# A change to a kernel

A Trainium2 kernel in Tile. Each change is traced through the code before it is run; then its result is given, and at the end why.

## The inputs

From the reference program:

~~~python
D_MODEL = 1024
BATCH = 1
SEQ = 256
DEPTH = 2
CHUNK = 64
Q_BLOCK = 128
NORM_EPS = 1e-6
POOL_WIDTH = D_MODEL // 4
POOL_GROUPS = 4
POOL_GROUP_DIM = POOL_WIDTH // POOL_GROUPS
POOL_WINDOWS = (2, 4, 8, 16)
CONV_WIDTH = D_MODEL // 4
CONV_K = 3
SGU_WIDTH = D_MODEL // 4
SGU_GROUPS = 4
SGU_GROUP_DIM = SGU_WIDTH // SGU_GROUPS
SGU_SEG = 128
DIFF_HEADS = 4
DIFF_QK_DIM = 64
DIFF_V_DIM = 2 * DIFF_QK_DIM
ATTN_WIDTH = DIFF_HEADS * DIFF_V_DIM
REL_BUCKETS = 32
REL_MAX_DIST = 128
N_SOFTMAX_MAPS = 2 * DIFF_HEADS
N_BRANCH = 4
D_FF = 2816
N_EXPERTS = 8
TOP_K = 2
D_FF_EXPERT = 3584
N_DENSE = (DEPTH + 1) // 2
N_MOE = DEPTH // 2
OFF_POOL = 0
OFF_CONV = OFF_POOL + POOL_WIDTH
OFF_SGU = OFF_CONV + 3 * CONV_WIDTH
OFF_ATTN = OFF_SGU + 2 * SGU_WIDTH
OFF_GATE = OFF_ATTN + 3 * ATTN_WIDTH
IN_COLS = OFF_GATE + N_BRANCH * D_MODEL
kernel_name = "hybrid_pool_conv_sgu_diffattn_moe"
~~~

The reference program's inputs, by name, type and shape:

~~~text
x: float32 [1, 256, 1024]
rel_bias: float32 [32, 8]
norm1_g: float32 [2, 1024]
w_in: float32 [2, 1024, 7168]
pool_w: float32 [2, 4, 64, 64]
pool_scale: float32 [2, 256]
conv_w: float32 [2, 3, 256]
sgu_ln_g: float32 [2, 256]
sgu_w: float32 [2, 4, 128, 128]
sgu_b: float32 [2, 4, 128]
q_norm_g: float32 [2, 64]
k_norm_g: float32 [2, 64]
diff_lambda: float32 [2, 4, 64]
subln_g: float32 [2, 128]
w_branch_pool: float32 [2, 256, 1024]
w_branch_conv: float32 [2, 256, 1024]
w_branch_sgu: float32 [2, 256, 1024]
w_branch_attn: float32 [2, 512, 1024]
w_out: float32 [2, 1024, 1024]
norm2_g: float32 [2, 1024]
ffn_w_gate_up: float32 [1, 1024, 5632]
ffn_w_down: float32 [1, 2816, 1024]
router_w: float32 [1, 1024, 8]
moe_w_gate_up: float32 [1, 8, 1024, 7168]
moe_w_down: float32 [1, 8, 3584, 1024]
~~~

## The kernel

This version passes the check below. Parts that the changes do not touch are left out, as marked.

~~~python
import math
from contextlib import ExitStack
import numpy as np
import concourse.bass as bass
import concourse.tile as tile
from concourse import mybir
from concourse._compat import with_exitstack
F32 = mybir.dt.float32
F32R = mybir.dt.float32r
I32 = mybir.dt.int32
U32 = mybir.dt.uint32
AF = mybir.ActivationFunctionType
OP = mybir.AluOpType
AX = mybir.AxisListType
S = 256
D = 1024
KT = 8
HEADS = 4
OFF_POOL, OFF_CONV, OFF_SGU, OFF_ATTN, OFF_GATE = 0, 256, 1024, 1536, 3072
IN_COLS = 7168
D_FF = 2816
FE = 3584
NE = 8
EPS = 1e-6
NEG = -1e30
RAW_BUFS = 8
AHEAD = 4
HL_BUFS = 6
@with_exitstack
def trunk(ctx: ExitStack, tc: tile.TileContext, x, rel_bias, norm1_g, w_in, pool_w, pool_scale,
          conv_w, sgu_ln_g, sgu_w, sgu_b, q_norm_g, k_norm_g, diff_lambda, subln_g,
          w_branch_pool, w_branch_conv, w_branch_sgu, w_branch_attn, w_out, norm2_g,
          ffn_w_gate_up, ffn_w_down, router_w, moe_w_gate_up, moe_w_down,
          c_bucket, c_count, out):
    nc = tc.nc
    mm = nc.tensor.matmul
    V = nc.vector
    A = nc.scalar
    const = ctx.enter_context(tc.tile_pool(name="const", bufs=1))
    rawp = ctx.enter_context(tc.tile_pool(name="raw", bufs=RAW_BUFS))
    hlp = ctx.enter_context(tc.tile_pool(name="hl", bufs=HL_BUFS))
    psm = ctx.enter_context(tc.tile_pool(name="psm", bufs=4, space=bass.MemoryType.PSUM))
    dram = ctx.enter_context(tc.tile_pool(name="scratch", bufs=1, space=bass.MemoryType.DRAM))
    ctx.enter_context(tc.manual_schedule())
    def cols(w, c0):
        return (w[:, c0:c0 + 256].rearrange("(k p) c -> p k c", p=128), (8, 256))
    def rows(w, r0):
        return (w[r0:r0 + 256, :].rearrange("(k p) c -> p k c", p=128), (2, 1024))
    def wide(w, half, c0):
        return (w[half * 512:half * 512 + 512, c0:c0 + 512].rearrange("(k p) c -> p k c", p=128), (4, 512))
    blocks = []
    for l in range(2):
        def gates(b):
            return [cols(w_in[l], OFF_GATE + b * D + 256 * i) for i in range(4)]
        def projection(w):
            return [rows(w[l], 256 * i) for i in range(w.shape[1] // 256)]
        blocks += [cols(w_in[l], OFF_ATTN + 256 * i) for i in range(6)]
        blocks += [cols(w_in[l], OFF_POOL + 256 * i) for i in range(4)]
        blocks += projection(w_branch_pool) + gates(0)
        blocks += [cols(w_in[l], OFF_SGU + 256 * i) for i in range(2)]
        blocks += projection(w_branch_conv) + gates(1)
        blocks += projection(w_branch_sgu) + gates(2)
        blocks += projection(w_branch_attn) + gates(3)
        blocks += projection(w_out)
        if l == 0:
            n = D_FF // 256
            for j in range(n + 1):
                if j < n:
                    blocks += [cols(ffn_w_gate_up[0], 256 * j), cols(ffn_w_gate_up[0], D_FF + 256 * j)]
                if j:
                    blocks += [rows(ffn_w_down[0], 256 * (j - 1))]
    GE = FE // 512
    NG = NE * GE
    def expert_blocks():
        for i in range(NG + 1):
            if i < NG:
                e, j = divmod(i, GE)
                for c0 in (512 * j, FE + 512 * j):
                    blocks.extend([wide(moe_w_gate_up[0, e], 0, c0), wide(moe_w_gate_up[0, e], 1, c0)])
            if i:
                e, j = divmod(i - 1, GE)
                blocks.extend([rows(moe_w_down[0, e], 512 * j), rows(moe_w_down[0, e], 512 * j + 256)])
    expert_blocks()
    pos = {"prep": 0, "use": 0}
    ready = {}
    raw = {}
    fetched = set()
    def fetch(u):
        i, half = divmod(u, 2)
        if u in fetched:
            return
        src, (a, c) = blocks[i]
        hs = slice(half * a // 2, (half + 1) * a // 2)
        if half == 0:
            raw[i] = rawp.tile([128, a, c], F32, tag="raw", name="raw")
        if i < 2 or i >= len(blocks) - 4:
            fetched.add(u)
            nc.sync.dma_start(raw[i][:, hs], src[:, hs])
        else:
            fetched.update((u, u + 1))
            nc.sync.dma_start(raw[i], src)
    def prep(u):
        fetch(u)
        i, half = divmod(u, 2)
        a, c = blocks[i][1]
        t = raw[i][:, half * a // 2:(half + 1) * a // 2]
        h = hlp.tile([128, a // 2, c], F32R, tag="h", name="wh")
        lo = hlp.tile([128, a // 2, c], F32R, tag="l", name="wl")
        A.copy(h, t)
        V.tensor_sub(lo, t, h.bitcast(F32))
        ready[u] = (h, lo)
    def prep_to(u):
        while pos["prep"] <= u:
            prep(pos["prep"])
            pos["prep"] += 1
    def nxt():
        u = pos["use"]
        pos["use"] += 1
        prep_to(min(u + AHEAD, 2 * len(blocks) - 1))
        return ready.pop(u)
    def mm3(o, lh, ll, rh, rl, start, stop):
        mm(o, lh, rh, start=start, stop=False, skip_group_check=True)
        mm(o, lh, rl, start=False, stop=False, skip_group_check=True)
        mm(o, ll, rh, start=False, stop=stop, skip_group_check=True)
    loaded = {"set": None}
    TANH_SETS = ("exp_and_others", "gelu_and_others", "silu_and_others")
    def act_set(*names):
        if loaded["set"] not in names:
            A.preload_act_table_set(names[0])
            loaded["set"] = names[0]
    LN_EXP = "natural_log_exp_and_others"
    psa = {}
    def bank(tag="mm"):
        return (psm if tag == "mm" else psa["p"]).tile([128, 512], F32, tag=tag, name=tag)
    vrow = const.tile([128, 128], F32, name="vrow")
    nc.gpsimd.memset(vrow, 0.0)
    A.dma_start(vrow[0:16], norm1_g.rearrange("l (k p) -> (l k) p", p=128))
    act_set(LN_EXP)
    def vector_rows():
        A.dma_start(vrow[16:32], norm2_g.rearrange("l (k p) -> (l k) p", p=128))
        A.dma_start(vrow[32:36], pool_scale.rearrange("l (k p) -> (l k) p", p=128))
        A.dma_start(vrow[36:48], conv_w.rearrange("l j (k p) -> (l j k) p", p=128))
        A.dma_start(vrow[48:50], subln_g)
        for h in range(2):
            A.dma_start(vrow[50:52, h * 64:h * 64 + 64], q_norm_g)
            A.dma_start(vrow[52:54, h * 64:h * 64 + 64], k_norm_g)
    jp = const.tile([128, 128], F32, name="jp")
    nc.gpsimd.iota(jp, pattern=[[1, 128]], base=0, channel_multiplier=-1,
                   allow_small_or_imprecise_dtypes=True)
    ident = const.tile([128, 128], F32, name="ident")
    V.tensor_scalar(ident, jp, 0.0, None, op0=OP.is_equal)
    ones = const.tile([128, 128], F32, name="ones")
    V.memset(ones, 1.0)
    hT = const.tile([128, KT, S], F32, tag="h", name="hT")
    cv = const.tile([128, 128], F32, name="cv")
    g2c = cv[:, 24:32]
    dense = ExitStack()
    dw = dense.enter_context(tc.tile_pool(name="dense", bufs=1))
    psa["p"] = dense.enter_context(tc.tile_pool(name="psa", bufs=4, space=bass.MemoryType.PSUM))
    xt = dw.tile([128, 2, D], F32, tag="merged", name="xt")
    x2 = x[0].rearrange("(i p) d -> p i d", p=128)
    for i in range(2):
        nc.sync.dma_start(xt[:, :, i * 512:i * 512 + 512], x2[:, :, i * 512:i * 512 + 512])
        fetch(i)
    oneh = dw.tile([32, 384], F32, tag="at", name="oneh")
    nc.gpsimd.dma_start(oneh, c_bucket)
    rbt = dw.tile([32, 8], F32, name="rbt")
    nc.gpsimd.dma_start(rbt, rel_bias)
    flip = dw.tile([128, 128], F32, name="flip")
    jq = dw.tile([128, 128], F32, tag="e", name="jq")
    nc.gpsimd.iota(jq, pattern=[[1, 128]], base=-127, channel_multiplier=1,
                   allow_small_or_imprecise_dtypes=True)
    V.tensor_scalar(flip, jq, 0.0, None, op0=OP.is_equal)
    pair = const.tile([128, 2], F32, name="pair")
    V.memset(pair, 0.0)
    V.memset(pair[0:64, 0:1], 1.0)
    V.memset(pair[64:128, 1:2], 1.0)
    count = const.tile([128, 2, 16], F32, name="count")
    xh = const.tile([128, KT, S], F32R, tag="xh", name="xh")
    xl = const.tile([128, KT, S], F32R, tag="xl", name="xl")
    rb = dw.tile([128, S], F32, name="rb")
    def bc2(t):
        return t[:, None, :].to_broadcast([128, 2, S])
    def v2(ps):
        return ps.rearrange("p (n t) -> p n t", n=2)
    def newton(r, r0, v, t):
        V.scalar_tensor_tensor(t, v, -0.5, r0, op0=OP.mult, op1=OP.mult)
        V.tensor_mul(t, t, r0)
        V.scalar_tensor_tensor(r, t, 1.5, r0, op0=OP.add, op1=OP.mult)
    def rs_begin(name, ss, n, r2=None):
        shape = list(ss.shape)
        v = dw.tile(shape, F32, tag=f"rs_{name}_v", name=f"rs_{name}_v")
        y = dw.tile(shape, F32, tag=f"rs_{name}_y", name=f"rs_{name}_y")
        t = dw.tile(shape, F32, tag=f"rs_{name}_t", name=f"rs_{name}_t")
        r = dw.tile(shape, F32, tag=f"rs_{name}_r", name=f"rs_{name}_r")
        if r2 is None:
            V.tensor_scalar(v, ss, 1.0 / n, EPS, op0=OP.mult, op1=OP.add)
        else:
            V.tensor_mul(v, ss, r2)
            V.tensor_scalar(v, v, 1.0 / n, EPS, op0=OP.mult, op1=OP.add)
        act_set(LN_EXP)
        A.activation(y, v, AF.Ln)
        A.activation(y, y, AF.Exp, scale=-0.5)
        return r, y, v, t
    def rs_end(rs):
        newton(*rs)
        return rs[0]
    def work(i, pad=0):
        return dw.tile([128, 2, S + pad], F32, tag=f"w{i}", name=f"w{i}")
    sqs = {}
    def norm_in(b, g):
        for k in (2 * b, 2 * b + 1):
            A.activation(xh[:, k], hT[:, k], AF.Copy, scale=g[:, k:k + 1])
            V.scalar_tensor_tensor(xl[:, k], hT[:, k], g[:, k:k + 1], xh[:, k].bitcast(F32),
                                   op0=OP.mult, op1=OP.subtract)
    def norm_sq():
        for b in range(4):
            sqs[b] = work(b)
            A.activation(sqs[b], hT[:, 2 * b:2 * b + 2], AF.Square)
            if b % 2:
                V.tensor_add(sqs[b], sqs[b], sqs[b - 1])
        V.tensor_add(sqs[3], sqs[3], sqs[1])
    nr = {}
    def norm_a():
        ps = bank()
        for i in range(2):
            for n in range(2):
                mm(ps[:, i:i + 1], sqs[3][:, n, i * 128:i * 128 + 128], ones[:, 0:1], start=(n == 0), stop=(n == 1))
        nr["rs"] = rs_begin("n", ps[:, 0:2], D)
        nr["tok"] = rs_end(nr["rs"])
    def norm_b():
        ps = bank()
        for i in range(2):
            nc.tensor.transpose(ps[:, i * 128:i * 128 + 128], nr["tok"][:, i:i + 1].to_broadcast([128, 128]), ident)
        V.tensor_copy(rb, ps[:, 0:S])
    def cm_block(ps):
        for half in range(2):
            h, lo = nxt()
            for kk in range(4):
                k = half * 4 + kk
                for n in range(2):
                    c = slice(n * 128, n * 128 + 128)
                    mm3(ps[:, n * S:n * S + S], h[:, kk, c], lo[:, kk, c], xh[:, k], xl[:, k],
                        k == 0 and n == 0, k == KT - 1)
    def tm_block(ps):
        for half in range(2):
            h, lo = nxt()
            for kk in range(4):
                k = half * 4 + kk
                for i in range(2):
                    t = slice(i * 128, i * 128 + 128)
                    mm3(ps[:, i * S:i * S + S], xh[:, k, t], xl[:, k, t], h[:, kk], lo[:, kk],
                        k == 0 and i == 0, k == KT - 1)
    def row_block(accs, yh, yl, k0, first, last, hook=None):
        def part(b, k, w):
            for n in range(2):
                c = slice((2 * b + n) * 128, (2 * b + n + 1) * 128)
                mm3(accs[b][:, n * S:n * S + S], w[0][:, 0, c], w[1][:, 0, c], yh[:, k0 + k], yl[:, k0 + k],
                    first and n == 0 and k == 0, last and k == 1)
        w = [nxt(), nxt()]
        for b in range(4):
            for k in range(2):
                part(b, k, w[k])
            if hook:
                hook(b)
    xin = {}
    def x_flip(b):
        ps = xin[b] = bank("ac")
        for n in range(2):
            for i in range(2):
                nc.tensor.transpose(ps[:, n * S + i * 128:n * S + i * 128 + 128],
                                    xt[:, i, (2 * b + n) * 128:(2 * b + n + 1) * 128], ident)
    def x_split(b):
        for n in range(2):
            k = 2 * b + n
            src = xin[b][:, n * S:n * S + S]
            A.activation(xh[:, k], src, AF.Copy, scale=cv[:, k:k + 1])
            V.scalar_tensor_tensor(xl[:, k], src, cv[:, k:k + 1], xh[:, k].bitcast(F32),
                                   op0=OP.mult, op1=OP.subtract)
    def x_keep(b):
        A.copy(hT[:, 2 * b:2 * b + 2], v2(xin[b]))
    x_flip(0)
    ps = bank()
    nc.tensor.transpose(ps[:, 0:16], vrow[0:16], ident[0:16, 0:16])
    V.tensor_copy(cv[:, 0:16], ps[:, 0:16])
    vector_rows()
    x_flip(1)
    x_split(0)
    x_split(1)
    prep_to(0)
    x_flip(2)
    x_flip(3)
    bias = dw.tile([128, 8, 256], F32, name="bias")
    ps = bank()
    mm(ps[0:8, :384], rbt, oneh, start=True, stop=True)
    vb = dw.tile([8, 384], F32, tag="e", name="vb")
    A.copy(vb, ps[0:8, :384])
    relb = dram.tile([8, 384], F32, name="relb")
    nc.gpsimd.dma_start(relb, vb)
    x_split(2)
    x_split(3)
    prep_to(1)
    for b in range(4):
        x_keep(b)
    nc.gpsimd.dma_start(count, c_count)
    def bias_rows():
        t = dw.tile([128, 8, 256], F32, tag="merged", name="brev")
        nc.gpsimd.dma_start(t, bass.AP(tensor=relb.tensor, offset=relb.offset, ap=[[1, 128], [384, 8], [1, 256]]))
        return t
    def place_bias(p):
        def f():
            ps = bank()
            mm(ps, flip, brev["t"][:, 2 * p:2 * p + 2].rearrange("p m k -> p (m k)"), start=True, stop=True)
            A.copy(bias[:, 2 * p:2 * p + 2], ps.rearrange("p (m k) -> p m k", m=2))
            nc.gpsimd.memset(bias[0:64, 2 * p:2 * p + 2, 192:256], NEG)
        return f
    brev = {}
    def vector_columns():
        ps = bank()
        nc.tensor.transpose(ps[:, 0:128], vrow, ident)
        V.tensor_copy(cv[:, 16:128], ps[:, 16:128])
    def token_mix(l, done):
# ... lines 323 to 327 left out
        def loads():
            dl = dw.tile([128, 4, 64], F32, tag="g1", name="dl")
            nc.gpsimd.dma_start(dl, bass.AP(tensor=diff_lambda.tensor, offset=diff_lambda.offset + l * 256,
                                            ap=[[0, 128], [64, 4], [1, 64]]))
            sw = dw.tile([128, 4, 128], F32, tag="g0", name="sw")
            nc.gpsimd.dma_start(sw, sgu_w[l].rearrange("g p q -> p g q"))
            pw = dw.tile([128, 2, 128], F32, tag="at", name="pw")
            nc.gpsimd.memset(pw, 0.0)
            lg = dw.tile([128, 256], F32, name="lg")
            sb = dw.tile([128, 2, 128], F32, name="sb")
            for s in range(2):
                h = slice(s * 64, s * 64 + 64)
                nc.gpsimd.dma_start(pw[h, :, h], pool_w[l, s:4:2].rearrange("t c d -> c t d"))
                nc.gpsimd.dma_start(sb[h], bass.AP(tensor=sgu_b.tensor, offset=sgu_b.offset + (l * 4 + s) * 128,
                                                   ap=[[0, 64], [256, 2], [1, 128]]))
            nc.gpsimd.dma_start(lg, bass.AP(tensor=sgu_ln_g.tensor, offset=sgu_ln_g.offset + l * 256,
                                            ap=[[0, 128], [1, 256]]))
            small.update(pw=pw, sw=sw, lg=lg, sb=sb, dl=dl)
        def gains():
            qg = dw.tile([128, 1], F32, name="qg")
            V.tensor_scalar(qg, cv[:, 50 + l:51 + l], 0.125, None, op0=OP.mult)
            sg = dw.tile([128, 1], F32, name="sg")
            V.tensor_scalar(sg, cv[:, 48 + l:49 + l], 1.0 - lam_init, None, op0=OP.mult)
            small.update(qg=qg, sg=sg)
        def lam_value():
            dl = small["dl"]
            pr = dw.tile([128, 2, 64], F32, tag="ysh", name="dlp")
            sm = dw.tile([128, 2], F32, name="dls")
            lam = dw.tile([128, 1], F32, name="lam")
            V.tensor_mul(pr, dl[:, 0:4:2], dl[:, 1:4:2])
            V.tensor_reduce(sm, pr, axis=AX.X, op=OP.add)
            act_set(LN_EXP, "exp_and_others")
            A.activation(sm, sm, AF.Exp)
            V.scalar_tensor_tensor(lam, sm[:, 0:1], lam_init, sm[:, 1:2], op0=OP.add, op1=OP.subtract)
            small.update(lam=lam)
        def sgu_weights():
            ps = bank()
            for g in range(4):
                nc.tensor.transpose(ps[:, g * 128:g * 128 + 128], small["sw"][:, g], ident)
            wt = dw.tile([128, 4, 128], F32, name="wt")
            V.tensor_copy(wt, ps.rearrange("p (g q) -> p g q", g=4))
            nc.gpsimd.affine_select(wt, wt, pattern=[[0, 4], [1, 128]], compare_op=OP.is_ge, fill=0.0,
                                    base=0, channel_multiplier=-1)
            small["wt"] = wt
        qk = [dw.tile([128, 4, S], F32, tag=n, name=n) for n in ("q", "k")]
        va = dw.tile([128, 2, 512], F32, name="va")
        qsq = {}
        def qk_evac(b):
            def f(ps):
                A.copy(qk[b // 2][:, 2 * (b % 2):2 * (b % 2) + 2], v2(ps))
                qsq[b] = work(b)
                A.activation(qsq[b], v2(ps), AF.Square)
            return f
        def qk_ss(w):
            def f():
                ps = bank()
                for t in range(4):
                    for i in range(2):
                        mm(ps[:, i * 8 + 2 * t:i * 8 + 2 * t + 2],
                           qsq[2 * w + t // 2][:, t % 2, i * 128:i * 128 + 128], pair, start=True, stop=True)
                r2 = dw.tile([128, 2], F32, name="r2")
                V.tensor_mul(r2, nr["tok"], nr["tok"])
                qsq["rs", w] = rs_begin("q", ps[:, 0:16].rearrange("p (i g) -> p i g", i=2), 64,
                                        r2[:, :, None].to_broadcast([128, 2, 8]))
            return f
        def qk_r(w):
            def f():
                r = rs_end(qsq["rs", w])
                V.tensor_mul(r, r, nr["tok"][:, :, None].to_broadcast([128, 2, 8]))
                x = qsq["r", w] = dw.tile([128, 2, 8, 64], F32, tag="ot", name="rx")
                for i in range(2):
                    A.copy(x[:, i], r[:, i, :, None].to_broadcast([128, 8, 64]))
            return f
        def qk_norm(w):
            def f():
                g = small["qg"] if w == 0 else cv[:, 52 + l:53 + l]
                r = qsq["r", w]
                for b in (2 * w, 2 * w + 1):
                    ps = bank()
                    for n in range(2):
                        t = 2 * (b - 2 * w) + n
                        for i in range(2):
                            nc.tensor.transpose(ps[:, n * S + i * 128:n * S + i * 128 + 128],
                                                r[:, i, 2 * t:2 * t + 2].rearrange("p g c -> p (g c)"), ident)
                    t = qk[w][:, 2 * (b % 2):2 * (b % 2) + 2]
                    V.scalar_tensor_tensor(t, t, g, v2(ps), op0=OP.mult, op1=OP.mult)
            return f
        def va_evac(b):
            def f(ps):
                for i in range(2):
                    A.activation(va[:, i, b * 256:b * 256 + 256], ps[:, i * S:i * S + S], AF.Copy,
                                 scale=nr["tok"][:, i:i + 1])
            return f
        att = {}
        halves = ((0, 256), (256, 384))
        def att_s(h, m):
            def f():
                if m == 0:
                    att[h] = (dw.tile([128, 2, 384], F32, tag="e", name="e"),
                              dw.tile([128, 2, 2], F32, tag="mx", name="mx", bufs=2),
                              dw.tile([128, 2, 2], F32, tag="sm", name="sm", bufs=2))
# ... lines 429 to 441 left out
        def att_d(h):
            def f():
                e, mx, sm = att[h]
                V.reciprocal(sm, sm)
                V.tensor_scalar(sm[:, 1], sm[:, 1], small["lam"], None, op0=OP.mult)
                for i, (a, z) in enumerate(halves):
                    V.tensor_scalar(e[:, 1, a:z], e[:, 1, a:z], sm[:, 1, i:i + 1], None, op0=OP.mult)
                for i, (a, z) in enumerate(halves):
                    V.scalar_tensor_tensor(e[:, 0, a:z], e[:, 0, a:z], sm[:, 0, i:i + 1], e[:, 1, a:z],
                                           op0=OP.mult, op1=OP.subtract)
                att[h] = e
            return f
        def att_t(h):
            def f():
                e = att[h]
                ps = bank()
                for j, c in enumerate((256, 0, 128)):
                    nc.tensor.transpose(ps[:, j * 128:j * 128 + 128], e[:, 0, c:c + 128], ident)
                at = dw.tile([128, 384], F32, tag="at", name="at")
                A.copy(at, ps[:, :384])
                att[h] = at
            return f
        def att_o(h):
            def f():
                if h == 0:
                    att["o"] = dw.tile([128, 4, S], F32, tag="ot", name="ot")
# ... lines 468 to 478 left out
        def att_ss(p):
            def f():
                ps = bank()
                for a in range(2):
                    for i in range(2):
                        mm(ps[:, 2 * a + i:2 * a + i + 1], att["sq"][:, a, i * 128:i * 128 + 128], ones[:, 0:1],
                           start=True, stop=True)
                att["rs"] = rs_begin("o", ps[:, 0:4], 128)
            return f
        def att_r():
            att["r"] = rs_end(att["rs"])
        def att_n(p):
            def f():
                ps = bank()
                for a in range(2):
                    for i in range(2):
                        nc.tensor.transpose(ps[:, a * S + i * 128:a * S + i * 128 + 128],
                                            att["r"][:, 2 * a + i:2 * a + i + 1].to_broadcast([128, 128]), ident)
                o = att["o"][:, 2 * p:2 * p + 2]
                V.scalar_tensor_tensor(o, o, small["sg"], v2(ps), op0=OP.mult, op1=OP.mult)
            return f
        def att_split(p):
            def f():
                if p == 0:
                    att["y"] = [dw.tile([128, 4, S], F32R, tag=n, name="yd" + n) for n in ("q", "k")]
                yd, ydl = att["y"]
                o, h = att["o"][:, 2 * p:2 * p + 2], yd[:, 2 * p:2 * p + 2]
                A.copy(h, o)
                V.tensor_sub(ydl[:, 2 * p:2 * p + 2], o, h.bitcast(F32))
            return f
        w = {}
        ys = {}
        def split(key, src):
            ys[key] = (dw.tile([128, 2, S], F32R, tag="ysh", name="ysh"),
                       dw.tile([128, 2, S], F32R, tag="ysl", name="ysl"))
            A.copy(ys[key][0], src)
            V.tensor_sub(ys[key][1], src, ys[key][0].bitcast(F32))
        def pool_evac(ps):
            for i, n in enumerate(("pa", "p2", "p4")):
                w[n] = work(i, 16)
                nc.gpsimd.memset(w[n][:, :, 0:16], 0.0)
            V.tensor_mul(w["pa"][:, :, 16:], v2(ps), bc2(rb))
        def pool_sums():
            e = 16 + S
            lo, hi = slice(0, 64), slice(64, 128)
            pa, p2, p4 = w["pa"], w["p2"], w["p4"]
            pd = w["pd"] = work(3)
            def take(part, t, src, win):
                V.tensor_mul(pd[part, t, 0:16], src[part, t, 16:32], count[part, t])
                V.scalar_tensor_tensor(pd[part, t, 16:], src[part, t, 32:], 1.0 / win, pa[part, t, 32:],
                                       op0=OP.mult, op1=OP.subtract)
# ... lines 530 to 536 left out
            take(hi, 1, p4, 16)
            V.tensor_sub(pd[:, :, 0:16], pd[:, :, 0:16], pa[:, :, 16:32])
        def pool_mix():
            ps = bank()
            for t in range(2):
                mm(ps[:, t * S:t * S + S], small["pw"][:, t], w["pd"][:, t], start=True, stop=True)
            for t in range(2):
                A.activation(w["pd"][:, t], ps[:, t * S:t * S + S], AF.Copy, scale=psc[:, t:t + 1])
        def conv_b(ps):
            w["cb"] = work(0)
            V.tensor_mul(w["cb"], v2(ps), bc2(rb))
        def conv_c(ps):
            w["cc"] = work(1)
            V.tensor_mul(w["cc"], v2(ps), bc2(rb))
        def conv_h(ps):
            cz = w["cz"] = work(2, 16)
            nc.gpsimd.memset(cz[:, :, 0:2], 0.0)
            V.tensor_mul(cz[:, :, 2:2 + S], v2(ps), bc2(rb))
            V.tensor_mul(cz[:, :, 2:2 + S], cz[:, :, 2:2 + S], w["cc"])
        def conv_mix():
            cc, cz = w["cc"], w["cz"]
            for t in range(2):
                V.tensor_scalar(cc[:, t], cz[:, t, 0:S], cw[:, t:t + 1], None, op0=OP.mult)
                V.scalar_tensor_tensor(cc[:, t], cz[:, t, 1:S + 1], cw[:, 2 + t:3 + t], cc[:, t],
                                       op0=OP.mult, op1=OP.add)
                V.scalar_tensor_tensor(cc[:, t], cz[:, t, 2:S + 2], cw[:, 4 + t:5 + t], cc[:, t],
                                       op0=OP.mult, op1=OP.add)
            V.tensor_mul(cc, cc, w["cb"])
        vs = dw.tile([128, 4, 2], F32, name="vs")
        def u_evac(ps):
            u = w["u"] = work(0)
            V.tensor_mul(u, v2(ps), bc2(rb))
            act_set("gelu_and_others")
            A.activation(u, u, AF.Gelu)
        def v_evac(ps):
            vn = w["vn"] = work(1)
            act_set("gelu_and_others")
            for i in range(2):
                A.activation(vn[:, i], ps[:, i * S:i * S + S], AF.Gelu, scale=nr["tok"][:, i:i + 1],
                             accum_out=vs[:, 0, i:i + 1])
        def v_norm():
            vn = w["vn"]
            V.tensor_scalar(vs[:, 0], vs[:, 0], 1.0 / 256, None, op0=OP.mult)
            s = work(2)
            for i in range(2):
                V.tensor_scalar(vn[:, i], vn[:, i], vs[:, 0, i:i + 1], None, op0=OP.subtract)
                A.activation(s[:, i], vn[:, i], AF.Square, accum_out=vs[:, 1, i:i + 1])
        def v_rs():
            w["rs"] = rs_begin("v", vs[:, 1], 256)
        def v_scale():
            vn, r = w["vn"], rs_end(w["rs"])
            for i in range(2):
                V.scalar_tensor_tensor(vn[:, i], vn[:, i], r[:, i:i + 1], small["lg"],
                                       op0=OP.mult, op1=OP.mult)
        def sgu_mix():
            vn, u = w["vn"], w["u"]
            ps = bank()
            for t in range(2):
                for s in range(2):
                    g = 2 * t + s
                    for n in range(2):
                        mm(ps[s * 64:s * 64 + 64, t * S + n * 128:t * S + n * 128 + 128],
                           vn[:, n, g * 64:g * 64 + 64], small["wt"][:, g], start=True, stop=True)
            sv = work(2)
            for t in range(2):
                V.tensor_add(sv[:, t].rearrange("p (n q) -> p n q", n=2),
# ... lines 603 to 605 left out
        acc = {}
        def project(yh, yl, n):
            acc["p"] = [bank("ac") for _ in range(4)]
            for j in range(n):
                row_block(acc["p"], yh, yl, 2 * j, j == 0, j == n - 1)
        def gate_evac(b, j):
            def f(ps):
                if b == 0 and j == 0:
                    acc["m"] = dw.tile([128, KT, S], F32, tag="merged", name="merged")
                g = acc["g"] = dw.tile([128, 2, S], F32, tag=f"g{j % 2}", name="gate")
                V.tensor_mul(g, v2(ps), bc2(rb))
                act_set(*TANH_SETS)
                A.activation(g, g, AF.Tanh, scale=0.5)
            return f
        def gate_merge(b, j):
            g = acc["g"]
            m = acc["m"][:, 2 * j:2 * j + 2]
            if b == 0:
                V.scalar_tensor_tensor(m, g, 1.0, v2(acc["p"][j]), op0=OP.add, op1=OP.mult)
            else:
                V.scalar_tensor_tensor(g, g, 1.0, v2(acc["p"][j]), op0=OP.add, op1=OP.mult)
                V.tensor_add(m, m, g)
        def merged_split(j):
            m = acc["m"][:, 2 * j:2 * j + 2]
            A.copy(xh[:, 2 * j:2 * j + 2], m)
            V.tensor_sub(xl[:, 2 * j:2 * j + 2], m, xh[:, 2 * j:2 * j + 2].bitcast(F32))
        side = {}
        def at(i, *fs):
            side.setdefault(i, []).extend(fs)
        at(2, qk_ss(0))
        at(3, qk_r(0))
        at(3, *((vector_columns, gains) if l == 0 else (gains,)))
        at(4, qk_norm(0), qk_ss(1))
        at(5, qk_r(1))
        at(7, lam_value)
        at(8, sgu_weights)
        at(6, qk_norm(1), pool_sums)
        at(8, pool_mix)
        at(9, lambda: split("a", w["pd"]))
        at(10, conv_mix)
        at(11, lambda: split("b", w["cc"]))
        at(16, v_norm)
        at(17, v_rs)
        at(18, v_scale)
        at(19, sgu_mix)
        at(20, lambda: split("c", w["u"]))
        if l == 0:
            for p in range(4):
# ... lines 654 to 657 left out
            at(i + 2, att_d(h))
            at(i + 3, att_t(h))
            at(i + 4, att_o(h))
        for p, i in enumerate((17, 23)):
            at(i, att_ss(p))
            at(i + 1, att_r)
            at(i + 2, att_n(p))
            at(i + 3, att_split(p))
        for i in side:
            side[i].sort(key=lambda f: 0 if "att_t" in f.__qualname__ else 1)
        n = 0
        def after():
            nonlocal n
            for f in side.pop(n, []):
                f()
            n += 1
        def block(f, kind=cm_block, first=(), last=()):
            ps = bank()
            kind(ps)
            for s in first:
                s()
            f(ps)
            after()
            for s in last:
                s()
        def gates(b):
            for j in range(4):
                block(gate_evac(b, j), first=[lambda: merged_split(0)] if b == 3 and j == 3 else (),
                      last=[lambda: gate_merge(b, j)])
        if l == 0:
            loads()
            brev["t"] = bias_rows()
            norm_sq()
        block(qk_evac(0), last=(norm_a, loads) if l else (norm_a,))
        block(qk_evac(1), last=(norm_b,))
        for b in range(2, 4):
            block(qk_evac(b))
        for b in range(2):
            block(va_evac(b), tm_block)
        for f in (pool_evac, conv_b, conv_c, conv_h):
            block(f)
        project(*ys["a"], 1)
        after()
        gates(0)
        block(u_evac)
        block(v_evac, tm_block)
        project(*ys["b"], 1)
        after()
        gates(1)
        project(*ys["c"], 1)
        after()
        gates(2)
        assert not side, side
        project(*att["y"], 2)
        gates(3)
        for j in range(1, 4):
            merged_split(j)
        accs = [bank() for _ in range(4)]
        for j in range(4):
            row_block(accs, xh, xl, 2 * j, j == 0, j == 3, residual(accs, 0.5, done) if j == 3 else None)
    def residual(accs, scale, done):
        def f(b):
            V.scalar_tensor_tensor(hT[:, 2 * b:2 * b + 2], v2(accs[b]), scale, hT[:, 2 * b:2 * b + 2],
                                   op0=OP.mult, op1=OP.add)
            done(b)
        return f
    def then_norm(g):
        def done(b):
            if b:
                norm_in(b - 1, g)
            if b == 3:
                norm_in(3, g)
                norm_sq()
        return done
    def ffn(done):
        n = D_FF // 256
        accs = [bank("ac") for _ in range(4)]
        act = {}
        for j in range(n + 1):
            if j < n:
                pg = bank()
                cm_block(pg)
                if j == 0:
                    norm_a()
                tg = work(j % 2)
                tu = work(2 + j % 2)
                act_set("silu_and_others")
                if j:
                    V.tensor_mul(tg, v2(pg), bc2(rb))
                    A.activation(tg, tg, AF.Silu)
                pu = bank()
                cm_block(pu)
                if j == 0:
                    norm_b()
                    V.tensor_mul(tg, v2(pg), bc2(rb))
                    A.activation(tg, tg, AF.Silu)
                V.tensor_mul(tu, v2(pu), bc2(rb))
                V.tensor_mul(tu, tu, tg)
                ah = dw.tile([128, 2, S], F32R, tag=f"g{j % 2}", name="ah")
                al = dw.tile([128, 2, S], F32R, tag=("ysh", "ysl")[j % 2], name="al")
                A.copy(ah, tu)
                V.tensor_sub(al, tu, ah.bitcast(F32))
                act[j] = (ah, al)
            if j:
                row_block(accs, *act.pop(j - 1), 0, j == 1, j == n, residual(accs, 1.0, done) if j == n else None)
    token_mix(0, then_norm(cv[:, 16:24]))
    ffn(then_norm(cv[:, 8:16]))
    moe = ctx.enter_context(ExitStack())
    rwg = const.tile([128, KT, NE], F32, name="rwg")
    nc.gpsimd.dma_start(rwg, router_w[0].rearrange("(k p) e -> p k e", p=128))
    V.tensor_mul(rwg, rwg, g2c[:, :, None].to_broadcast([128, KT, NE]))
    iota8 = const.tile([128, NE], F32, name="iota8")
    nc.gpsimd.iota(iota8, pattern=[[1, NE]], base=0, channel_multiplier=0, allow_small_or_imprecise_dtypes=True)
    tri = const.tile([128, 128], F32, name="tri")
    V.tensor_scalar(tri, jp, 0.0, None, op0=OP.is_gt)
    slots = const.tile([128, 128], F32, name="slots")
    nc.gpsimd.iota(slots, pattern=[[1, 128]], base=0, channel_multiplier=0, allow_small_or_imprecise_dtypes=True)
    ssq = const.tile([128, 2, 2], F32, name="ssq")
    th = const.tile([128, 2, D], F32R, tag="xh", name="th")
    tl = const.tile([128, 2, D], F32R, tag="xl", name="tl")
    tok = {}
    def logits(b):
        if b == 0:
            tok["l"] = bank("ac")
        for k in (2 * b, 2 * b + 1):
            for i in range(2):
                mm(tok["l"][:, i * 8:i * 8 + 8], hT[:, k, i * 128:i * 128 + 128], rwg[:, k],
                   start=(i == 0 and k == 0), stop=(k == KT - 1), skip_group_check=True)
    def to_tokens(half):
        for i in range(2):
            ps = tok[half, i] = bank("ac" if i + 2 * half < 3 else "mm")
            for j in range(4):
                nc.tensor.transpose(ps[:, j * 128:j * 128 + 128],
                                    hT[:, half * 4 + j, i * 128:i * 128 + 128], ident)
    def tok_hi(half, i):
        c = slice(half * 512, half * 512 + 512)
        A.copy(th[:, i, c], tok[half, i])
    def tok_lo(half, i):
        c = slice(half * 512, half * 512 + 512)
        V.tensor_sub(tl[:, i, c], tok[half, i], th[:, i, c].bitcast(F32))
    def tok_sq(half, i):
        s = dw.tile([128, 2, S], F32, tag=f"w{i}", name="tsq")
        A.activation(s.rearrange("p n t -> p (n t)"), tok[half, i], AF.Square, accum_out=ssq[:, half, i:i + 1])
    def routed(b):
        if b:
            logits(b - 1)
        if b == 2:
            to_tokens(0)
        if b == 3:
            for i in range(2):
                tok_hi(0, i)
                tok_lo(0, i)
# ... lines 810 to 812 left out
    lg = const.tile([128, 2, NE], F32, name="lg")
    V.tensor_copy(lg, tok["l"][:, 0:16].rearrange("p (i e) -> p i e", i=2))
    top = const.tile([128, 2, 8], F32, name="top")
    idx = const.tile([128, 2, 8], U32, name="idx")
    idf = const.tile([128, 2, 2], F32, name="idf")
    msk = const.tile([128, 2, 2, NE], F32, name="msk")
    M = const.tile([128, 2, NE], F32, name="M")
# ... lines 820 to 823 left out
    for i in range(2):
        V.tensor_tensor(msk[:, i], iota8[:, None, :].to_broadcast([128, 2, NE]),
                        idf[:, i, :, None].to_broadcast([128, 2, NE]), op=OP.is_equal)
    V.tensor_add(M, msk[:, :, 0], msk[:, :, 1])
    pp = bank()
# ... lines 829 to 834 left out
    posm = const.tile([128, 2, NE], F32, name="posm")
    V.tensor_scalar(posm, M, -4096.0, 4096.0, op0=OP.mult, op1=OP.add)
    V.tensor_add(posm, posm, pp[:, 0:16].rearrange("p (i e) -> p i e", i=2))
    for half in range(2):
        for i in range(2):
            tok_sq(half, i)
    dense.close()
    md = moe.enter_context(tc.tile_pool(name="moe", bufs=1, reuse_waits="tile"))
    psy = moe.enter_context(tc.tile_pool(name="psy", bufs=2, space=bass.MemoryType.PSUM))
    sel = {}
    def one_hot(p, src):
        s = md.tile([128, 2, 256], F32R, tag="sel", name="sel")
        for i in range(2):
            for a in range(2):
                V.tensor_scalar(s[:, i, a * 128:a * 128 + 128], slots, src[:, i, 2 * p + a:2 * p + a + 1], None,
                                op0=OP.is_equal)
        return s
    XH, XL = {}, {}
    def gather(p):
        s = sel[p]
        XH[p] = md.tile([128, KT, 256], F32R, tag="gxh", name="gxh", bufs=2)
        XL[p] = md.tile([128, KT, 256], F32R, tag="gxl", name="gxl", bufs=2)
        for kk in range(4):
            gather_part(p, kk)
    def gather_part(p, kk):
        s = sel[p]
        ps = bank()
        for n in range(2):
# ... lines 863 to 865 left out
            for i in range(2):
                mm(o, th[:, i, c], s[:, i], start=(n == 0 and i == 0), stop=False, skip_group_check=True)
                mm(o, tl[:, i, c], s[:, i], start=False, stop=(i == 1), skip_group_check=True)
        for n in range(2):
# ... lines 870 to 877 left out
    st = md.tile([128, 8, 2], F32, name="st")
    tab = md.tile([128, 2, NE, 2], F32, name="tab")
# ... lines 880 to 898 left out
    ST = {}
    def pair_meta(p):
        s = sel[p]
        sf = s.bitcast(F32)
        ps = psy.tile([128, 512], F32, tag="tr", name="tr")
        rw = md.tile([128, 2, 2], F32, tag="rw", name="rw", bufs=2)
# ... lines 905 to 909 left out
        ps = psy.tile([128, 512], F32, tag="tr", name="tr")
# ... lines 911 to 914 left out
        t = md.tile([128, 2, 256], F32R, tag="selt", name="selt", bufs=2)
# ... lines 916 to 919 left out
    most = md.tile([128, 1], F32, name="most")
    mosti = md.tile([128, 1], I32, name="mosti")
    def count_tokens():
        pc = psy.tile([128, 512], F32, tag="tr", name="tr")
        mm(pc[:, 0:8], ones, M[:, 0], start=True, stop=False)
        mm(pc[:, 0:8], ones, M[:, 1], start=False, stop=True)
        V.tensor_reduce(most, pc[:, 0:8], axis=AX.X, op=OP.max)
        V.tensor_copy(mosti, most)
    h2 = const.tile([128, 2, D], F32, tag="h", name="h2")
    acts = {}
    yacc = {}
    def up(e, meta=None):
# ... lines 932 to 934 left out
        def gate():
            tg = md.tile([128, 512], F32, tag="tg", name="tg")
            act_set("silu_and_others")
            A.activation(tg, res[0], AF.Silu, scale=slot_rw[e][:, 0:1])
            return tg
# ... lines 940 to 954 left out
        ta = md.tile([128, 512], F32, tag="ta", name="ta")
        V.scalar_tensor_tensor(ta, res[1], slot_rw[e][:, 0:1], tg, op0=OP.mult, op1=OP.mult)
        return ta
    def flip_act(ta):
        ps = psy.tile([128, 512], F32, tag="tr", name="tr")
        for j in range(4):
            nc.tensor.transpose(ps[:, j * 128:j * 128 + 128], ta[:, j * 128:j * 128 + 128], ident)
        ah = md.tile([128, 4, 128], F32R, tag="ah", name="ah", bufs=2)
        al = md.tile([128, 4, 128], F32R, tag="al", name="al", bufs=2)
        A.copy(ah, ps.rearrange("p (j t) -> p j t", j=4))
        V.tensor_sub(al, ps.rearrange("p (j t) -> p j t", j=4), ah.bitcast(F32))
        return ah, al
    def down(e, j, ah, al, mid):
        if j == 0:
            yacc[e] = [psy.tile([128, 512], F32, tag=f"y{n}", name="y", bufs=1) for n in range(2)]
        for f in range(4):
            h, lo = nxt()
            if f == 2:
                mid()
            for n in range(2):
                c = slice(n * 512, n * 512 + 512)
                mm3(yacc[e][n], ah[:, f], al[:, f], h[:, 0, c], lo[:, 0, c], j == 0 and f == 0,
                    j == GE - 1 and f == 3)
    YS = {}
    def y_out(e):
        w = slot_rw[e][:, 1:2]
        yh = md.tile([128, D], F32R, tag="yh", name="yh")
        yl = md.tile([128, D], F32R, tag="yl", name="yl")
        for n in range(2):
            c = slice(n * 512, n * 512 + 512)
            A.activation(yh[:, c], yacc[e][n], AF.Copy, scale=w)
            V.scalar_tensor_tensor(yl[:, c], yacc[e][n], w, yh[:, c].bitcast(F32),
                                   op0=OP.mult, op1=OP.subtract)
        YS[e] = (yh, yl)
    def scatter(e, part):
        yh, yl = YS[e]
        n, i = divmod(part, 2)
        c = slice(n * 512, n * 512 + 512)
        ps = psy.tile([128, 512], F32, tag="tr", name="tr")
        mm(ps, ST[e][:, i * 128:i * 128 + 128], yh[:, c], start=True, stop=False)
        mm(ps, ST[e][:, i * 128:i * 128 + 128], yl[:, c], start=False, stop=True)
        V.tensor_add(h2[:, i, c], h2[:, i, c], ps)
    o2 = out[0].rearrange("(i p) d -> p i d", p=128)
    def experts(src):
        first = src is posm
        for i in range(NG + 1):
            e, j = divmod(i, GE)
            if i < NG:
# ... lines 1003 to 1005 left out
                if e % 2 == 1 and e + 1 < NE:
                    p = e // 2 + 1
                    if j == 2:
                        sel[p] = one_hot(p, src)
                        XH[p] = md.tile([128, KT, 256], F32R, tag="gxh", name="gxh", bufs=2)
                        XL[p] = md.tile([128, KT, 256], F32R, tag="gxl", name="gxl", bufs=2)
# ... lines 1012 to 1019 left out
            def flip():
                if i < NG:
                    acts[i] = flip_act(ta)
# ... lines 1023 to 1037 left out
    with tc.If(over > 128):
        expert_blocks()
        pos2 = md.tile([128, 2, NE], F32, name="pos2")
# ... lines 1041 to 1045 left out
_INS = ['x', 'rel_bias', 'norm1_g', 'w_in', 'pool_w', 'pool_scale', 'conv_w', 'sgu_ln_g', 'sgu_w', 'sgu_b',
# ... lines 1047 to 1049 left out
_OUTS = [((1, 256, 1024), 'float32')]
# ... lines 1051 to 1064 left out
def kernel(**inputs):
# ... lines 1066 to 1071 left out
    for name, a in given.items():
        a = np.ascontiguousarray(a)
        arrays[f"in_{name}_dram"] = a
        args.append(nc.dram_tensor(f"in_{name}_dram", a.shape, mybir.dt.from_np(a.dtype), kind="ExternalInput").ap())
    for i, (shape, dtype) in enumerate(_OUTS):
        args.append(nc.dram_tensor(f"out_{i}_dram", shape, mybir.dt.from_np(np.dtype(dtype)),
# ... lines 1078 to 1083 left out
~~~

## The check

Each version is built for the chip and then run in the instruction-level simulator with its race detector on. The run must end, and the outputs must be finite and agree with the reference within bounds. A version can fail by a data race, a semaphore race, a deadlock, NaN or inf, wrong values, a read of memory that it has not written, or a refusal by the build. The simulator fills memory that was never written with NaN and refuses most reads of bytes that still belong to an earlier tile. Tile gives a tile its slot at its first write; tiles of one tag take their slots in the order in which the code first writes them, while other ready work may be reordered; a deadlock over slots is found when the kernel is built.

## Change 1, to the kernel above

~~~diff
--- before.py
+++ after.py
@@ -54,13 +54,15 @@
             return [cols(w_in[l], OFF_GATE + b * D + 256 * i) for i in range(4)]
         def projection(w):
             return [rows(w[l], 256 * i) for i in range(w.shape[1] // 256)]
-        blocks += [cols(w_in[l], OFF_ATTN + 256 * i) for i in range(6)]
-        blocks += [cols(w_in[l], OFF_POOL + 256 * i) for i in range(4)]
-        blocks += projection(w_branch_pool) + gates(0)
+        def branch(b, w):
+            g = gates(b)
+            return g[:1] + projection(w) + g[1:]
+        blocks += [cols(w_in[l], OFF_ATTN + 256 * i) for i in range(5)]
+        blocks += [cols(w_in[l], OFF_POOL), cols(w_in[l], OFF_ATTN + 256 * 5)]
+        blocks += [cols(w_in[l], OFF_CONV + 256 * i) for i in range(3)]
+        blocks += branch(0, w_branch_pool)
         blocks += [cols(w_in[l], OFF_SGU + 256 * i) for i in range(2)]
-        blocks += projection(w_branch_conv) + gates(1)
-        blocks += projection(w_branch_sgu) + gates(2)
-        blocks += projection(w_branch_attn) + gates(3)
+        blocks += branch(1, w_branch_conv) + branch(2, w_branch_sgu) + branch(3, w_branch_attn)
         blocks += projection(w_out)
         if l == 0:
             n = D_FF // 256
@@ -137,13 +139,13 @@
     A.dma_start(vrow[0:16], norm1_g.rearrange("l (k p) -> (l k) p", p=128))
     act_set(LN_EXP)
     def vector_rows():
-        A.dma_start(vrow[16:32], norm2_g.rearrange("l (k p) -> (l k) p", p=128))
-        A.dma_start(vrow[32:36], pool_scale.rearrange("l (k p) -> (l k) p", p=128))
-        A.dma_start(vrow[36:48], conv_w.rearrange("l j (k p) -> (l j k) p", p=128))
-        A.dma_start(vrow[48:50], subln_g)
+        nc.sync.dma_start(vrow[16:32], norm2_g.rearrange("l (k p) -> (l k) p", p=128))
+        nc.sync.dma_start(vrow[32:36], pool_scale.rearrange("l (k p) -> (l k) p", p=128))
+        nc.sync.dma_start(vrow[36:48], conv_w.rearrange("l j (k p) -> (l j k) p", p=128))
+        nc.sync.dma_start(vrow[48:50], subln_g)
         for h in range(2):
-            A.dma_start(vrow[50:52, h * 64:h * 64 + 64], q_norm_g)
-            A.dma_start(vrow[52:54, h * 64:h * 64 + 64], k_norm_g)
+            nc.sync.dma_start(vrow[50:52, h * 64:h * 64 + 64], q_norm_g)
+            nc.sync.dma_start(vrow[52:54, h * 64:h * 64 + 64], k_norm_g)
     jp = const.tile([128, 128], F32, name="jp")
     nc.gpsimd.iota(jp, pattern=[[1, 128]], base=0, channel_multiplier=-1,
                    allow_small_or_imprecise_dtypes=True)
@@ -162,6 +164,9 @@
     for i in range(2):
         nc.sync.dma_start(xt[:, :, i * 512:i * 512 + 512], x2[:, :, i * 512:i * 512 + 512])
         fetch(i)
+    for u in (2, 3):
+        fetch(u)
+    vector_rows()
     oneh = dw.tile([32, 384], F32, tag="at", name="oneh")
     nc.gpsimd.dma_start(oneh, c_bucket)
     rbt = dw.tile([32, 8], F32, name="rbt")
@@ -233,9 +238,11 @@
         for i in range(2):
             nc.tensor.transpose(ps[:, i * 128:i * 128 + 128], nr["tok"][:, i:i + 1].to_broadcast([128, 128]), ident)
         V.tensor_copy(rb, ps[:, 0:S])
-    def cm_block(ps):
+    def cm_block(ps, mid=None):
         for half in range(2):
             h, lo = nxt()
+            if half and mid:
+                mid()
             for kk in range(4):
                 k = half * 4 + kk
                 for n in range(2):
@@ -277,13 +284,13 @@
             A.activation(xh[:, k], src, AF.Copy, scale=cv[:, k:k + 1])
             V.scalar_tensor_tensor(xl[:, k], src, cv[:, k:k + 1], xh[:, k].bitcast(F32),
                                    op0=OP.mult, op1=OP.subtract)
-    def x_keep(b):
-        A.copy(hT[:, 2 * b:2 * b + 2], v2(xin[b]))
+    def x_keep():
+        for b in range(4):
+            A.copy(hT[:, 2 * b:2 * b + 2], v2(xin[b]))
     x_flip(0)
     ps = bank()
     nc.tensor.transpose(ps[:, 0:16], vrow[0:16], ident[0:16, 0:16])
     V.tensor_copy(cv[:, 0:16], ps[:, 0:16])
-    vector_rows()
     x_flip(1)
     x_split(0)
     x_split(1)
@@ -300,8 +307,6 @@
     x_split(2)
     x_split(3)
     prep_to(1)
-    for b in range(4):
-        x_keep(b)
     nc.gpsimd.dma_start(count, c_count)
     def bias_rows():
         t = dw.tile([128, 8, 256], F32, tag="merged", name="brev")
@@ -638,10 +643,11 @@
         at(4, qk_norm(0), qk_ss(1))
         at(5, qk_r(1))
         at(7, lam_value)
-        at(8, sgu_weights)
-        at(6, qk_norm(1), pool_sums)
-        at(8, pool_mix)
-        at(9, lambda: split("a", w["pd"]))
+        at(9 if l == 0 else 5, sgu_weights)
+        at(5, pool_sums)
+        at(6, qk_norm(1))
+        at(7, pool_mix)
+        at(8, lambda: split("a", w["pd"]))
         at(10, conv_mix)
         at(11, lambda: split("b", w["cc"]))
         at(16, v_norm)
@@ -661,8 +667,8 @@
         for p, i in enumerate((17, 23)):
             at(i, att_ss(p))
             at(i + 1, att_r)
-            at(i + 2, att_n(p))
-            at(i + 3, att_split(p))
+            at(i + 3 - p, att_n(p))
+            at(i + 4 - p, att_split(p))
         for i in side:
             side[i].sort(key=lambda f: 0 if "att_t" in f.__qualname__ else 1)
         n = 0
@@ -680,36 +686,32 @@
             after()
             for s in last:
                 s()
-        def gates(b):
+        def gates(b, y):
             for j in range(4):
-                block(gate_evac(b, j), first=[lambda: merged_split(0)] if b == 3 and j == 3 else (),
-                      last=[lambda: gate_merge(b, j)])
+                block(gate_evac(b, j), first=[lambda: merged_split(0)] if b == 3 and j == 3 else ())
+                if j == 0:
+                    project(*y(), 2 if b == 3 else 1)
+                    after()
+                gate_merge(b, j)
         if l == 0:
             loads()
             brev["t"] = bias_rows()
-            norm_sq()
-        block(qk_evac(0), last=(norm_a, loads) if l else (norm_a,))
-        block(qk_evac(1), last=(norm_b,))
-        for b in range(2, 4):
-            block(qk_evac(b))
-        for b in range(2):
-            block(va_evac(b), tm_block)
-        for f in (pool_evac, conv_b, conv_c, conv_h):
+        block(qk_evac(0), last=(x_keep, norm_sq) if l == 0 else (loads,))
+        block(qk_evac(1), last=(norm_a,))
+        block(qk_evac(2), last=(norm_b,))
+        block(qk_evac(3))
+        block(va_evac(0), tm_block)
+        block(pool_evac)
+        block(va_evac(1), tm_block)
+        for f in (conv_b, conv_c, conv_h):
             block(f)
-        project(*ys["a"], 1)
-        after()
-        gates(0)
+        gates(0, lambda: ys["a"])
         block(u_evac)
         block(v_evac, tm_block)
-        project(*ys["b"], 1)
-        after()
-        gates(1)
-        project(*ys["c"], 1)
-        after()
-        gates(2)
+        gates(1, lambda: ys["b"])
+        gates(2, lambda: ys["c"])
+        gates(3, lambda: att["y"])
         assert not side, side
-        project(*att["y"], 2)
-        gates(3)
         for j in range(1, 4):
             merged_split(j)
         accs = [bank() for _ in range(4)]
@@ -732,32 +734,37 @@
     def ffn(done):
         n = D_FF // 256
         accs = [bank("ac") for _ in range(4)]
-        act = {}
+        act, tg = {}, {}
+        def silu(j, pg):
+            t = tg[j] = work(j % 2)
+            V.tensor_mul(t, v2(pg), bc2(rb))
+            act_set("silu_and_others")
+            A.activation(t, t, AF.Silu)
+        def combine(j, pu):
+            tu = work(2 + j % 2)
+            V.tensor_mul(tu, v2(pu), bc2(rb))
+            V.tensor_mul(tu, tu, tg.pop(j))
+            ah = dw.tile([128, 2, S], F32R, tag=f"g{j % 2}", name="ah")
+            al = dw.tile([128, 2, S], F32R, tag=("ysh", "ysl")[j % 2], name="al")
+            A.copy(ah, tu)
+            V.tensor_sub(al, tu, ah.bitcast(F32))
+            act[j] = (ah, al)
+        def scaled(pg, pu):
+            norm_b()
+            silu(0, pg)
+            combine(0, pu)
         for j in range(n + 1):
             if j < n:
                 pg = bank()
-                cm_block(pg)
-                if j == 0:
-                    norm_a()
-                tg = work(j % 2)
-                tu = work(2 + j % 2)
-                act_set("silu_and_others")
+                cm_block(pg, (lambda: scaled(*first)) if j == 1 else None)
                 if j:
-                    V.tensor_mul(tg, v2(pg), bc2(rb))
-                    A.activation(tg, tg, AF.Silu)
+                    silu(j, pg)
                 pu = bank()
-                cm_block(pu)
-                if j == 0:
-                    norm_b()
-                    V.tensor_mul(tg, v2(pg), bc2(rb))
-                    A.activation(tg, tg, AF.Silu)
-                V.tensor_mul(tu, v2(pu), bc2(rb))
-                V.tensor_mul(tu, tu, tg)
-                ah = dw.tile([128, 2, S], F32R, tag=f"g{j % 2}", name="ah")
-                al = dw.tile([128, 2, S], F32R, tag=("ysh", "ysl")[j % 2], name="al")
-                A.copy(ah, tu)
-                V.tensor_sub(al, tu, ah.bitcast(F32))
-                act[j] = (ah, al)
+                cm_block(pu, norm_a if j == 0 else None)
+                if j:
+                    combine(j, pu)
+                else:
+                    first = pg, pu
             if j:
                 row_block(accs, *act.pop(j - 1), 0, j == 1, j == n, residual(accs, 1.0, done) if j == n else None)
     token_mix(0, then_norm(cv[:, 16:24]))
~~~

### Trace

1. The diff, in order.
 - Block list: `branch(b, w)` puts the first gate block before the projection, and POOL moves between ATTN blocks 4 and 5.
 - `vector_rows`: its DMAs into `vrow[16:54]` move from the ScalarE queue to the SP queue.
 - `fetch(2)`, `fetch(3)` and `vector_rows()` are called right after the x loads.
 - `cm_block` gets a `mid` hook.
 - `x_keep` loops over all four `xin` banks (tag `ac`), and its call leaves the prologue.
 - Side table: `sgu_weights`, `pool_sums`, `pool_mix`, `split("a")`, `att_n` and `att_split` change index.
 - `gates(b, y)` does the projection after its first gate block. `norm_sq`, `norm_a` and `norm_b` change place (tags `w0` to `w3`).
 - `ffn`: `silu`, `combine` and `scaled` delay the first block's evacuation (tags `w*`, `g*`, `ysh`, `ysl`, PSUM tag `mm`).

2. Does the order of `blocks` match the order of `nxt()`? The list reads ATTN 0 to 4, POOL, ATTN 5, three CONV blocks, gate 0, pool projection, gates 1 to 3. The calls read `qk_evac(0..3)`, `va_evac(0)`, `pool_evac`, `va_evac(1)`, `conv_b/c/h`, then `gates(0, ...)`, which takes one gate block, `project(*y(), 1)`, and three gates. SGU's two blocks precede branch 1 in both. Branch 3 has `w.shape[1] // 256` = 512 / 256 = 2 row blocks, and the call passes 2. `OFF_CONV` is 256, so the three CONV sources equal the old POOL list's items 1 to 3. The orders agree.

3. Do the early fetches disturb the raw slots? `fetch(2)` has i = 1, half 0, and makes `raw[1]`; `fetch(3)` writes its other half. Two of the eight slots are taken, and later `fetch` calls find these units in `fetched`.

4. Can the moved `vrow` writes meet an unordered access? The gpsimd memset of `vrow` precedes them in code, so Tile gives the SP DMAs a dependency on it. The first transpose reads only `vrow[0:16]`. The whole-tile read in `vector_columns` comes at side index 3, after every write. Tile generates the waits from the recorded accesses, and DMA operands lie in SBUF and DRAM.

5. Do the `ac` banks last until the delayed `x_keep`? `psa` has 4 `ac` slots, held by `xin[0..3]`. The next `bank("ac")` is in `project`, after count 10. `x_keep` runs after the first block, so the banks are free by then. The other PSUM work in between uses tag `mm`.

6. Now the moved `norm_sq`, for l = 0. The call is `block(qk_evac(0), last=(x_keep, norm_sq) if l == 0 else (loads,))`. Inside `block` the order is `kind(ps)`, `f(ps)`, `after()`, then `for s in last: s()`.
 - `f` is `qk_evac(0)`: `qsq[b] = work(b)` makes a tile of tag `w0`, and `A.activation(qsq[b], v2(ps), AF.Square)` writes it. It takes the slot.
 - `after()` has n = 0, and the printed entries hold nothing there.
 - `x_keep` copies to `hT`. Then `norm_sq` at b = 0 does `sqs[b] = work(b)`, again tag `w0`, and `A.activation(sqs[b], hT[:, 0:2], AF.Square)`.
 How many slots does `w0` have? `dw` is `tc.tile_pool(name="dense", bufs=1)`, and `work` passes no `bufs`, so there is one.

7. When is `qsq[0]` released? Its reader is `qk_ss(0)`, registered by `at(2, qk_ss(0))`: `mm(..., qsq[2 * w + t // 2][:, t % 2, ...], pair, ...)`, with t = 0 and 1 reading `qsq[0]` and t = 2 and 3 reading `qsq[1]`. Index 2 is the `after()` of `block(qk_evac(2))`, two blocks later. So the first write of `sqs[0]` waits for a matmul issued later in the code.

8. Can that matmul run while `sqs[0]` waits? Before it on TensorE stands `norm_a`, last of `block(qk_evac(1), ...)`, whose matmuls read `sqs[3]`. That tile is built by `V.tensor_add` from `sqs[0]` through `sqs[1]`, so it needs the stuck write. Independently, `qk_ss(0)` reads `qsq[1]`, a tile of tag `w1`. Tag `w1` is first written by `sqs[1]` and then by `qsq[1]`, in code order. `sqs[1]` is released only after its add into `sqs[3]`, and the in-place add `V.tensor_add(sqs[b], sqs[b], sqs[b - 1])` at b = 1 needs `sqs[0]`. The chain closes: `sqs[0]` waits for `qsq[0]`'s release, that waits for `qk_ss(0)`, that needs `qsq[1]`, that needs `sqs[1]` released, and that needs `sqs[0]`. Reordering ready work cannot help, because each link is a data or slot dependency.

9. Did the old order avoid this? There `norm_sq()` ran before `block(qk_evac(0))`. `sqs[0]` was finished by the b = 1 add, `sqs[3]` was read by `norm_a` after block 0, and only later tiles took the slots. For l = 1, `norm_sq` still runs in `then_norm`'s `done(3)`, before any `qsq`, so that layer has no such knot.

10. The remaining side moves. `pool_evac` is at count 5, after `qk_ss(1)` at 4 has read `qsq[2]` and `qsq[3]`, so `work(0..3)` there is free. `pool_sums` at 5, `pool_mix` at 7, `split("a")` at 8 and the projection after count 10 follow each other. `sw` (tag `g0`) is read at 9 or 5, before gate 0 writes `g0` at count 10. `att_split(1)` lands at 26, before `att["y"]` is used after 27. Some of the attention entries are left out and are not judged.

11. `ffn`: `first = pg, pu` is set at j = 0 and read inside the j = 1 hook. Bank slots in `mm` go `pg`, `pu`, `norm_a`'s bank, the next `pg`, then `norm_b`'s bank. The last reuses a slot only after `pg` and `pu` are held, and `norm_a`'s bank is released by `rs_begin`'s vector read. Whichever free slot serves, four suffice. `sqs[3]` is read before `combine(1)` takes `w3`. Nothing fails here.

12. Weighing: the only fault found is the slot cycle on `w0` in layer 0, certain on every schedule. It is met when the kernel is built, since a tile takes its slot at its first write and a deadlock over slots shows at that stage. Races, values and stale reads would need a run that does not begin. The forecast is a deadlock.

Verdict before the run: it deadlocks (chance of passing: 4 in 100).

### Result

The version deadlocked.

~~~text
DeadlockException: Deadlock detected!
Tile w0_270 (needed by I-271, InstActivation from kernel.py::224) is waiting for a slot of tag 'w0' (without tag= or offset=, a tile's tag is its name) of pool 'dense' (bufs=1); all of that tag's slots are held by w0_264.
Tile raw_944 (needed by I-945, InstDMACopy from kernel.py::103) is waiting for a slot of tag 'raw' (without tag= or offset=, a tile's tag is its name) of pool 'raw' (bufs=8); all of that tag's slots are held by raw_282, raw_359, raw_444, raw_520, raw_612, raw_699, raw_776, raw_866.
If the tiles on a line above must be live at the same time, raise bufs= for their tag or give some of them another tag.
  line 1086, in kernel: with tile.TileContext(nc) as tc:
~~~

## Trying a fix

Step 6 found it: `w0_270` is `sqs[0]` (the activation at kernel.py::224), and `w0_264`, holding the only `w0` slot, is `qsq[0]`. The `raw_944` line with its eight held slots is the stalled weight stream behind it. `norm_sq` must be written before `qk_evac(0)` makes `qsq[0]`.

~~~diff
--- before.py
+++ after.py
@@ -697,5 +697,5 @@
             loads()
             brev["t"] = bias_rows()
-        block(qk_evac(0), last=(x_keep, norm_sq) if l == 0 else (loads,))
+        block(qk_evac(0), first=(x_keep, norm_sq) if l == 0 else (), last=() if l == 0 else (loads,))
         block(qk_evac(1), last=(norm_a,))
         block(qk_evac(2), last=(norm_b,))
~~~

`first` runs after the first block's matmuls and before its evacuation, so the delay of `x_keep` stays. `sqs[0]` is released by the add at b = 1 before `qsq[0]` needs it; `sqs[1]` and `sqs[2]` follow by their adds, and `norm_a` reads `sqs[3]` before `qsq[3]`. Layer 1 keeps its order. No tile or byte is added. The remaining risk is a hidden fault in the other moves, especially around left-out attention entries; the printed slot orders hold. Chance of passing: 88 in 100.

The patched version passed the check.

The run confirms that with `first=(x_keep, norm_sq)` the kernel builds and passes the whole check, though the patched version was not run on a chip. The patch cures the fault. `x_keep` and `norm_sq` still follow the first block's matmuls; what is given up is placing them after its evacuation, whose tile `qsq[0]` now waits for the slot of tag `w0` until the add at b = 1 has read `sqs[0]`. Giving each of the four `sqs` tiles a tag of its own would be another place to mend, at the price of space; it was not tried. One shared tag with one slot would not do, since `sqs[0]` and `sqs[1]` must be live together for the add.

## Why change 1 failed

The deciding rule is the check's own: a tile takes its slot at its first write, and tiles of one tag are first written in code order. The code gives the single slot, since `work` passes no `bufs` and `dense` has `bufs=1`. With one slot, an earlier tile whose last reader depends on a later tile of the same tag can therefore never be released, and the later tile never gets the slot. The kernel before the change was protected by `norm_sq()` standing before `block(qk_evac(0)`.

On a chip. The build stops while the instructions are being ordered, so no program exists and nothing reaches a chip.

The trace in hindsight. The forecast was right. Step 6 decided it; steps 7 and 8 closed the cycle. Step 6 lists the order in `block` without the `first` hook; it is empty in that call, but it is the place the repair uses. Recounted: `qk_ss(0)` sits at index 2, `att_split(1)` at 23 + 4 - 1 = 26, and `gates(3, ...)` starts at 27, as stated. The pass of the patched version agrees with steps 2, 4 and 11, since the lines they judge stand in it unchanged. It does not run step 5's order, because it moves `x_keep` from after the first block into `first`. Step 10 set aside left-out attention entries, and step 5's sentence that the other PSUM work uses tag `mm` rests partly on left-out lines too; the patched version passed with them in place. The trace named no second fault, and none showed.

To carry over. When a call is moved past another that first-writes a tile of the same tag, list the first writes per tag in the new code order. Where a tile finds all slots of its tag held, check that at least one holder can be released without that tile, following data, slot and engine-order dependencies. With one slot, that means the only holder.
